# A change to a kernel

A Trainium2 kernel in Tile. Each change is traced through the code before it is run; then its result is given, and at the end why.

## The inputs

From the reference program:

~~~python
D_MODEL = 1024
BATCH = 1
SEQ = 2048
DEPTH = 1
DN_HEADS = 8
DN_HEAD_DIM = 128
DN_WIDTH = DN_HEADS * DN_HEAD_DIM
DN_CONV = 3
DN_CHUNK = 64
HY_WIDTH = 1024
HY_CONV = 3
HY_POS_DIM = 33
HY_FILTER_HIDDEN = 64
HY_MIN_DECAY = 3.07
HY_MAX_DECAY = 15.35
NORM_EPS = 1e-6
IN_SIZES = (3 * DN_WIDTH, DN_WIDTH, 2 * DN_HEADS, 2 * DN_HEADS,
            3 * HY_WIDTH, HY_WIDTH, 2 * D_MODEL)
IN_WIDTH = 4 * DN_WIDTH + 4 * DN_HEADS + 4 * HY_WIDTH + 2 * D_MODEL
kernel_name = "hybrid_gdn_hyena_parallel_encoder"
_drawn_inputs = setup_inputs
def setup_inputs(seed: int = 0) -> dict:
    key = jax.random.key(seed)
    ks = jax.random.split(key, 24)
    f32 = jnp.float32
    nrm = lambda k, shape, scale: jax.random.normal(k, shape, f32) * scale
    Dp = DEPTH
    x = jax.random.normal(ks[0], (BATCH, SEQ, D_MODEL), f32)
    norm_in_w = 1.0 + nrm(ks[1], (Dp, D_MODEL), 0.02)
    w_in = nrm(ks[2], (Dp, D_MODEL, IN_WIDTH), D_MODEL ** -0.5)
    dn_conv_w = nrm(ks[3], (Dp, DN_CONV, 3 * DN_WIDTH), DN_CONV ** -0.5)
    dn_a_log = jnp.log(jax.random.uniform(ks[4], (Dp, 2, DN_HEADS), f32, 1.0, 16.0))
    dt = jnp.exp(jax.random.uniform(ks[5], (Dp, 2, DN_HEADS), f32, math.log(1e-3), math.log(1e-1)))
    dn_dt_bias = dt + jnp.log(-jnp.expm1(-dt))
    dn_norm_w = 1.0 + nrm(ks[6], (Dp, DN_HEAD_DIM), 0.02)
    hy_conv_w = nrm(ks[7], (Dp, HY_CONV, 3 * HY_WIDTH), HY_CONV ** -0.5)
    hy_w1 = nrm(ks[8], (Dp, HY_POS_DIM, HY_FILTER_HIDDEN), HY_POS_DIM ** -0.5)
    hy_b1 = nrm(ks[9], (Dp, HY_FILTER_HIDDEN), 0.02)
    hy_w2 = nrm(ks[10], (Dp, HY_FILTER_HIDDEN, HY_FILTER_HIDDEN), HY_FILTER_HIDDEN ** -0.5)
    hy_b2 = nrm(ks[11], (Dp, HY_FILTER_HIDDEN), 0.02)
    hy_w3 = nrm(ks[12], (Dp, HY_FILTER_HIDDEN, 2 * HY_WIDTH), 0.1 * HY_FILTER_HIDDEN ** -0.5)
    hy_freq = 1.0 + nrm(ks[13], (Dp, HY_FILTER_HIDDEN), 0.02)
    base_decay = jnp.log(jnp.linspace(HY_MIN_DECAY, HY_MAX_DECAY, HY_WIDTH, dtype=f32))
    hy_log_decay = jnp.tile(base_decay, 2)[None, :] + nrm(ks[14], (Dp, 2 * HY_WIDTH), 0.05)
    hy_bias = nrm(ks[15], (Dp, HY_WIDTH), 0.1)
    w_dn_out = nrm(ks[16], (Dp, DN_WIDTH, D_MODEL), DN_WIDTH ** -0.5)
    w_hy_out = nrm(ks[17], (Dp, HY_WIDTH, D_MODEL), HY_WIDTH ** -0.5)
    w_out = nrm(ks[18], (Dp, D_MODEL, D_MODEL), D_MODEL ** -0.5)
    norm_out_w = 1.0 + nrm(ks[19], (D_MODEL,), 0.02)
    return {"x": x, "norm_in_w": norm_in_w, "w_in": w_in, "dn_conv_w": dn_conv_w,
            "dn_a_log": dn_a_log, "dn_dt_bias": dn_dt_bias, "dn_norm_w": dn_norm_w,
            "hy_conv_w": hy_conv_w, "hy_w1": hy_w1, "hy_b1": hy_b1, "hy_w2": hy_w2,
            "hy_b2": hy_b2, "hy_w3": hy_w3, "hy_freq": hy_freq, "hy_log_decay": hy_log_decay,
            "hy_bias": hy_bias, "w_dn_out": w_dn_out, "w_hy_out": w_hy_out, "w_out": w_out,
            "norm_out_w": norm_out_w}
def setup_inputs(seed=0):
    import zlib
    import numpy as np
    out = dict(_drawn_inputs(seed))
    spreads = {}
    factors = {'norm_in_w': 3.9,
     'dn_norm_w': 64.0,
     'hy_b1': 7.012,
     'hy_b2': 6.454,
     'hy_freq': 8.0,
     'norm_out_w': 8.045,
     'dn_a_log': 3.807,
     'dn_dt_bias': 2.7}
    for name, (base, spread) in spreads.items():
        noise = np.random.default_rng([zlib.crc32(name.encode()), seed]).standard_normal(out[name].shape)
        drawn = base * np.exp(spread * noise) if base else spread * noise
        out[name] = __import__('jax').numpy.asarray(drawn.astype(out[name].dtype))
    for name, factor in factors.items():
        out[name] = (out[name] * factor).astype(out[name].dtype)
    return out
~~~

## The kernel

This version passes the check below. Parts that the changes do not touch are left out, as marked.

~~~python
import math
from contextlib import ExitStack
from functools import partial
import numpy as np
import concourse.bacc as _bacc
import concourse.bass as bass
import concourse.tile as _tile
from concourse import mybir
from concourse.bass_utils import run_bass_kernel_spmd as _run
F32 = mybir.dt.float32
F32R = mybir.dt.float32r
AF = mybir.ActivationFunctionType
ALU = mybir.AluOpType
AX = mybir.AxisListType
PSUM = bass.MemoryType.PSUM
DRAM = bass.MemoryType.DRAM
L = 2048
D = 1024
H = 8
# ... lines 20 to 27 stand in the diff
    h = ((u + 0x7FF + ((u >> 12) & 1)) & np.uint32(0xFFFFF000)).view(np.float32)
    return [h, v - h]
def _fft_consts():
# ... lines 31 to 44 left out
    mi = np.zeros((32, 2, 64, 64, 2))
# ... lines 46 to 102 left out
    w3 = g(hy_w3)[0]
# ... lines 104 to 125 left out
def many(g, n):
    for i, _ in enumerate(g):
        if i % n == n - 1:
            yield
def pace(g, n, m):
    k = 0
    for i, _ in enumerate(g):
# ... lines 133 to 135 left out
class Ring:
    def __init__(self, pool, n, shape, dt, name):
        self.t = [pool.tile(shape, dt, name=f"{name}{i}") for i in range(n)]
        self.i = 0
    def next(self):
        t = self.t[self.i % len(self.t)]
        self.i += 1
        return t
class K:
    def __init__(self, nc, tc, A, out):
        self.nc, self.tc, self.A, self.out = nc, tc, A, out
        self.filler = iter(())
        self.later = []
    def load(self, out, in_):
        self.nc.sync.dma_start(out=out, in_=in_)
    def store(self, out, in_):
        self.nc.sync.dma_start(out=out, in_=in_)
    def split(self, h, l, src, eng_h=None, eng_l=None):
        nc = self.nc
        if eng_h == "act":
            nc.scalar.activation(h, src, AF.Copy)
        else:
            (eng_h or nc.vector).tensor_copy(h, src)
        (eng_l or nc.gpsimd).tensor_tensor(l, src, h.bitcast(F32), op=ALU.subtract)
    def mm3(self, ps, ah, al, bh, bl, first=True, last=True):
        nc = self.nc
        nc.tensor.matmul(ps, lhsT=ah, rhs=bh, start=first, stop=False)
        nc.tensor.matmul(ps, lhsT=ah, rhs=bl, start=False, stop=False)
        nc.tensor.matmul(ps, lhsT=al, rhs=bh, start=False, stop=last)
    def consts(self, pool, dram):
        nc, A = self.nc, self.A
        t = pool.tile([128, 6, 128], F32, name="masks")
        self.load(t, A["masks"])
        self.ms = [t[:, 0], t[:, 2]]
# ... lines 170 to 175 stand in the diff
        nc = self.nc
        P, N = y.shape
        k = pool.tile([P, N], F32, name="rk", tag=f"rk{P}")
# ... lines 179 to 188 left out
    def filt_hidden(self, pp, hd_dram):
        nc, tc, A = self.nc, self.tc, self.A
        N = 256
        with tc.tile_pool(name="fh", bufs=1, side="right") as cp:
# ... lines 193 to 206 left out
            for ck in range(L * 2 // N + 1):
# ... lines 208 to 216 left out
                if prev is not None:
                    p2 = pp.tile([128, N], F32, name="p2", tag="fb")
                    nc.tensor.matmul(p2, lhsT=w2, rhs=prev, start=True, stop=True)
                    y2 = cp.tile([128, N], F32, name="y2")
# ... lines 221 to 224 left out
                    for d in range(2):
                        ps_, cs = slice(64 * d, 64 * d + 64), slice(32 * d, 32 * d + 32)
# ... lines 227 to 232 left out
    def filt_taps(self, pp, hd_dram, rk_dram):
        nc, tc, A = self.nc, self.tc, self.A
        N = 256
        with tc.tile_pool(name="ft", bufs=1, side="right") as cp:
# ... lines 237 to 242 left out
            self.split(fkh, fkl, fk)
            prev = None
            for i in range(4 * 32 + 1):
                if i < 4 * 32:
# ... lines 247 to 253 stand in the diff
                        self.split(w3h, w3l, w3)
                        ld = cp.tile([128, N], F32, name="ld")
                        for r in range(4):
                            self.load(ld[32 * r:32 * r + 32], A["ld"][r % 2:r % 2 + 1, cs].broadcast_to([32, N]))
                        nc.scalar.activation(ld, ld, AF.Exp)
                    hd = cp.tile([128, 128], F32, name="hd", bufs=2)
                    self.load(hd, hd_dram[:, 128 * p:128 * p + 128])
                    hh = cp.tile([128, 128], F32R, name="hh", bufs=2)
                    hl = cp.tile([128, 128], F32R, name="hl", bufs=2)
# ... lines 263 to 274 stand in the diff
                    fl = cp.tile([128, N], F32R, name="fl", bufs=2)
                    self.split(fh, fl, f)
                if prev is not None:
# ... lines 278 to 284 stand in the diff
                    prev = (p, cs, fh, fl)
                yield
    def filt_freq(self, pp, rk_dram, kf_dram):
# ... lines 288 to 301 stand in the diff
                    h = cp.tile([128, N], F32R, name="h")
                    l = cp.tile([128, N], F32R, name="l")
# ... lines 304 to 310 stand in the diff
                    self.store(kf_dram[qs, :, qcs], ev)
                if i < 4 * 32:
                    prev = (s, cs, m, h, l)
                yield
    def conv_freq(self, pp, ru_dram, kf_dram, r2_dram):
        nc, tc, A = self.nc, self.tc, self.A
        sl = lambda t: t.rearrange("a (b s) c -> (a b) s c", s=32)
        ru, r2 = sl(ru_dram), sl(r2_dram)
        lo, hi = slice(0, 64), slice(64, 128)
        with tc.tile_pool(name="cf", bufs=2) as cp:
            prev = None
            for i in range(65):
                if i < 64:
                    s, c = i // 2, i % 2
                    cs = slice(512 * c, 512 * c + 512)
                    T = lambda n, dt=F32, b=1: cp.tile([128, 512], dt, name=n, bufs=b)
# ... lines 327 to 329 left out
                    raw = T("raw", b=2)
# ... lines 331 to 336 left out
                    else:
                        nc.gpsimd.memset(kk[:, 1], 0.0)
                        self.load(kk[lo, 0], kf_dram[s, lo, cs])
                        self.load(kk[64:65, 0], kf_dram[s, 64:65, cs])
                        self.load(kk[65:128, 0], kf_dram[s, 1:64, cs])
                        self.load(kk[1:64, 1], kf_dram[s, 65:128, cs])
                        self.load(kk[65:128, 1], kf_dram[s, 65:128, cs])
                    h, l = T("h", F32R, 3), T("l", F32R, 3)
# ... lines 345 to 351 stand in the diff
                    nc.gpsimd.tensor_tensor(y2, y2, kk[:, 1], op=ALU.mult)
                    nc.gpsimd.tensor_tensor(y, y, y2, op=ALU.add)
                    yh, yl = T("h", F32R, 3), T("l", F32R, 3)
                    self.split(yh, yl, y, eng_h="act", eng_l=nc.vector)
                if prev is not None:
# ... lines 357 to 363 stand in the diff
                    prev = (s, cs, m, yh, yl)
                yield
    def conv_back(self, pp, r2_dram, xz_dram, yg_dram):
        nc, tc, A = self.nc, self.tc, self.A
        with tc.tile_pool(name="cb", bufs=1) as cp:
            fi = cp.tile([128, 64], F32, name="fi")
            self.load(fi, A["fi"])
            for cb in range(8):
                xz = cp.tile([128, L], F32, name="xz")
                self.load(xz, xz_dram[cb])
# ... lines 374 to 380 stand in the diff
                        nc.tensor.matmul(ps[:, j], lhsT=r[:, j], rhs=fi, start=True, stop=True)
                    nc.vector.tensor_tensor(v(y), ps.rearrange("p a (u n) -> p (a u) n", n=32), v(xz), op=ALU.mult)
                    if g == 3:
                        self.store(yg_dram[cb], y)
                    yield
    def prep_h(self, xp, pp, nw, q):
        nc, A = self.nc, self.A
        ts_ = slice(256 * q, 256 * q + 256)
        S = [128, 4, 256]
# ... lines 390 to 399 left out
        ps = pp.tile([128, 256], F32, name="ss")
# ... lines 401 to 403 left out
        nc.scalar.activation(rb, ps, AF.Sqrt, scale=1.0 / D, bias=self.eps)
        nc.vector.reciprocal(rb, rb)
        for i in range(2):
            ks = slice(4 * i, 4 * i + 4)
# ... lines 408 to 411 left out
    def start(self, sz_dram):
        tc, A = self.tc, self.A
        with tc.tile_pool(name="x", bufs=1, side="right") as xp, tc.tile_pool(name="xw", bufs=4, side="right") as wp, \
                tc.tile_pool(name="xpp", bufs=2, space=PSUM) as pp, tc.tile_pool(name="xpj", bufs=3, space=PSUM) as pj:
# ... lines 416 to 418 left out
            for q in range(4):
# ... lines 420 to 423 left out
                if q < 2:
                    w.append(self.load_w(wp, A["wb"][24 + 2 * q + 1]))
                if q:
                    for h in range(4):
                        self.z_out(xp, h, q - 1, self.proj(pj, w[h], q - 1), sz_dram)
            for h in range(4):
# ... lines 430 to 447 stand in the diff
        ts_ = slice(512 * q, 512 * q + 512)
        for k in range(8):
            self.mm3(ps, w[0][:, k], w[1][:, k], self.hh[:, k, ts_], self.hl[:, k, ts_], k == 0, k == 7)
            if k in (2, 5, 7):
                next(self.filler, None)
# ... lines 453 to 459 left out
        nc.scalar.activation(out, ps, AF.Copy, scale=cw[:, 1:2])
# ... lines 461 to 472 left out
    def quarters(self, wp, pp, pool, src, cw, tag, done, w=None):
# ... lines 474 to 485 left out
    def hyena_in(self, wp, pp, tp, ru_dram, xz_dram):
        nc, tc, A = self.nc, self.tc, self.A
        cw = self.chy
        with tc.tile_pool(name="hy", bufs=1) as hp:
# ... lines 490 to 518 left out
                    pt = tp.tile([128, 4, 128], F32, name="pt")
# ... lines 520 to 524 left out
                    pt = tp.tile([128, 4, 128], F32, name="pt")
                    for j in range(4):
                        nc.tensor.matmul(pt[:, j], lhsT=fau[:, j % 2], rhs=ut[g // 2][:, 2 * (g % 2) + j // 2], start=True, stop=True)
                    ev = hp.tile([128, 4, 128], F32, name="ev", bufs=2)
# ... lines 529 to 557 left out
    def gates_in(self, pp, tp):
        nc, tc, A = self.nc, self.tc, self.A
        with tc.tile_pool(name="ba", bufs=2, side="right") as dp:
            raw = dp.tile([128, 8, 32], F32, name="baw", bufs=1)
# ... lines 562 to 567 left out
            for q in range(4):
                ps = pp.tile([64, 512], F32, name="pjb", tag="pj")
                for k in range(8):
                    for i, h in enumerate((self.hh, self.hl)):
# ... lines 572 to 574 left out
                bt = dp.tile([64, 512], F32, name="bt")
                nc.scalar.activation(bt, ps, AF.Copy)
# ... lines 577 to 588 stand in the diff
        with tc.tile_pool(name="di", bufs=2) as dp:
            def sums(h, j, sq, q):
                ps = tp.tile([128, 4], F32, name="pss", tag="pt")
                for c in range(4):
                    nc.tensor.matmul(ps[:, c:c + 1], lhsT=sq[:, 128 * c:128 * c + 128], rhs=self.ones[:, 0:1], start=True, stop=True)
# ... lines 594 to 596 left out
            def turn(h, r, q):
# ... lines 598 to 600 left out
                v = dp.tile([128, 4, 128], F32, name="sq")
                nc.vector.tensor_tensor(v, ps, self.kn[:, h, 4 * q:4 * q + 4].rearrange("p (a b) -> p a b", b=1).broadcast_to([128, 4, 128]), op=ALU.mult)
                put(h, 1, q, v)
                if q == 3:
                    ready(h)
# ... lines 606 to 615 stand in the diff
                put(h, (2, 0)[j], q, r.rearrange("p (c t) -> p c t", c=4))
                sq = dp.tile([128, 512], F32, name="sq")
                nc.gpsimd.tensor_tensor(sq, r, r, op=ALU.mult)
                self.later.append(partial(sums, h, j, sq, q))
            for h in range(H):
# ... lines 621 to 628 left out
    def gates_out(self, wp, pp, gt_dram):
        nc, tc, A = self.nc, self.tc, self.A
        with tc.tile_pool(name="go", bufs=2) as dp:
            for b in range(16):
                w = self.load_w(wp, A["wb"][64 + b])
                for q in range(4):
                    ps = self.proj(pp, w, q)
                    th = dp.tile([128, 512], F32, name="th")
                    nc.scalar.activation(th, ps, AF.Tanh, scale=0.5)
                    self.store(gt_dram[b, :, 512 * q:512 * q + 512], th)
    def gates_small(self, dp, pba):
        nc, A = self.nc, self.A
        V = nc.vector
        S = [128, NCH, 16]
# ... lines 643 to 647 left out
        nc.scalar.activation(e, e, AF.Exp, scale=-1.0)
# ... lines 649 to 652 left out
        V.tensor_tensor(self.beta, m, r, op=ALU.mult)
# ... lines 654 to 661 left out
        nc.scalar.activation(e, e, AF.Exp, scale=-1.0)
# ... lines 663 to 676 left out
        nc, A = self.nc, self.A
# ... lines 678 to 686 left out
    def delta_scalars(self, pool):
        S = [128, NCH, 16]
        self.mhalf = pool.tile([128, NCH], F32, name="mhalf")
# ... lines 690 to 696 stand in the diff
    def key_scalars(self, pool, h, j):
        nc = self.nc
        s = self.ss[:, j, h]
        nc.vector.tensor_scalar(s, s, EPS, None, op0=ALU.add)
# ... lines 701 to 703 left out
        rk = pool.tile([128, NCH], F32, name="rk")
        nc.vector.reciprocal(rk, s)
# ... lines 706 to 712 stand in the diff
        for g in range(4):
            cs = slice(4 * g, 4 * g + 4)
            col = lambda t, d: t[:, cs, 8 * d + h:8 * d + h + 1].broadcast_to(S4)
            kq, pk = [], []
            for n, i in (("ka", 0), ("qa", 2)):
                t = P.tile(S4, F32, name=n)
                self.load(t, kvq[h][cs, :, i].rearrange("c p t -> p c t"))
                kq.append(t)
            yield
            for r, n in enumerate("ab"):
                t = pp.tile(S4, F32, name="pk" + n, tag="f" + n)
                for j in range(4):
# ... lines 725 to 731 stand in the diff
                nc.tensor.matmul(pd, lhsT=self.ms[d], rhs=gm, start=True, stop=True)
                e = gm
                nc.scalar.activation(e, pd, AF.Exp)
                o = P.tile(S4, F32, name="co")
                nc.gpsimd.tensor_tensor(o, e, col(self.an, d), op=ALU.mult)
# ... lines 737 to 758 stand in the diff
            n = 31 - j
            t = P.tile([128, 240], F32, name="tm")
            tv = t[:, :n * j].rearrange("p (a b) -> p a b", b=j)
            nc.vector.tensor_tensor(tv, x[:, j + 1:, j:j + 1].broadcast_to([128, n, j]),
                                    x[:, j:j + 1, :j].broadcast_to([128, n, j]), op=ALU.mult)
            nc.vector.tensor_tensor(x[:, j + 1:, :j], x[:, j + 1:, :j], tv, op=ALU.add)
            if j % 3 == 0:
                yield
        nc.gpsimd.affine_select(x, x, pattern=[[1, 32], [-1, 32]], compare_op=ALU.is_gt, fill=0.0,
                                base=0, channel_multiplier=0)
# ... lines 769 to 847 stand in the diff
            for d in range(2):
                h, c = at(n, d)
                a = P.tile([128, 3, 128], F32, name=f"kvq{d}", bufs=3)
                self.load(a, kvq[h][c])
                b = P.tile([128, 2, 128], F32, name=f"ep{d}", bufs=3)
# ... lines 853 to 862 left out
        def finish(h, g, o, msq):
            cs = slice(4 * g, 4 * g + 4)
# ... lines 865 to 871 left out
            ps = pp.tile([128, 4, 128], F32, name="tr", tag="tr")
# ... lines 873 to 952 left out
        for _ in fin:
            pass
    def evac(self, o, i):
        self.ne = getattr(self, "ne", 0) + 1
        if self.ne % 2:
            self.nc.scalar.activation(o, i, AF.Copy)
        else:
# ... lines 960 to 970 stand in the diff
        N = ts_.stop - ts_.start
        r = []
        for cb in range(8):
            f = rp.tile([128, N], F32, name="rf", bufs=2)
            self.load(f, src[cb, :, ts_])
# ... lines 976 to 980 left out
    def dn_out(self, w, pp, og_dram, gt_dram, mh_dram):
        nc, tc = self.nc, self.tc
        with tc.tile_pool(name="ro", bufs=2) as rp:
            yield
            for q in range(4):
                ts_ = slice(512 * q, 512 * q + 512)
                r = self.rows(rp, og_dram, ts_, 10)
                for b in range(8):
                    gt = rp.tile([128, 512], F32, name="gt")
# ... lines 990 to 997 stand in the diff
            for _ in self.filler:
                pass
    def hy_out(self, wy, wo, pp, yg_dram, gt_dram, mh_dram):
        nc, tc, A = self.nc, self.tc, self.A
        N = 256
        with tc.tile_pool(name="rh", bufs=2) as rp:
            nw = rp.tile([128, D], F32, name="now", bufs=1)
            self.load(nw, A["nout"].broadcast_to([128, D]))
            def last(t, mh, ml):
                ts_ = slice(128 * t, 128 * t + 128)
                os_ = slice(128 * (t % 2), 128 * (t % 2) + 128)
                x = rp.tile([128, D], F32, name="x")
                self.load(x, A["x"][ts_])
                sq = rp.tile([128, 2], F32, name="sq")
                for c in range(2):
# ... lines 1013 to 1020 stand in the diff
                r = rp.tile([128, 1], F32, name="r")
                nc.vector.tensor_tensor(r, sq[:, 0:1], sq[:, 1:2], op=ALU.add)
                nc.scalar.activation(r, r, AF.Sqrt, scale=1.0 / D, bias=self.eps)
# ... lines 1024 to 1027 left out
            for e in range(L // N + 1):
                if e < L // N:
                    ts_ = slice(N * e, N * e + N)
                    r = self.rows(rp, yg_dram, ts_, 10)
                    mh = rp.tile([128, 8, N], F32R, name="mh")
                    ml = rp.tile([128, 8, N], F32R, name="ml")
                    for b in range(8):
                        gt = rp.tile([128, N], F32, name="gt")
                        self.load(gt, gt_dram[b, :, ts_])
                        ex = rp.tile([128, N], F32, name="ex")
# ... lines 1038 to 1044 stand in the diff
                if prev:
                    for t in range(2):
                        last(2 * (e - 1) + t, *prev)
                prev = (mh, ml)
    def run(self):
        nc, tc, A = self.nc, self.tc, self.A
        with tc.tile_pool(name="dr", bufs=1, space=DRAM) as dr, tc.tile_pool(name="c", bufs=1) as cp:
            T = lambda n, *s: dr.tile(list(s), F32, name=n)
            ru, rk, r2 = T("ru", 32, 128, D), T("rk", 32, 128, D), T("r2", 32, 128, D)
# ... lines 1054 to 1063 stand in the diff
            with ExitStack() as right:
                with tc.tile_pool(name="hT", bufs=1) as hp:
                    self.hh = hp.tile([128, 8, L], F32R, name="hh")
                    self.hl = hp.tile([128, 8, L], F32R, name="hl")
# ... lines 1068 to 1074 stand in the diff
                                    yield from self.filt_freq(fp, rk, kf)
                                self.filler = pace(filter1(), 3, 4)
                                self.hyena_in(wp, pp, tp, ru, xz)
                                for _ in self.filler:
                                    pass
                            self.delta_scalars(right.enter_context(tc.tile_pool(name="sc", bufs=1, side="right", **rt)))
# ... lines 1081 to 1087 stand in the diff
                        P = right.enter_context(tc.tile_pool(name="ch", bufs=1, side="right", **rt))
                        cps = right.enter_context(tc.tile_pool(name="chp", bufs=1, space=PSUM, **rt))
                        self.filler = many(self.chain(P, cps, kvq, ep, sz, og), 2)
                        self.gates_out(wp, pp, gt)
                        for _ in self.filler:
# ... lines 1093 to 1099 stand in the diff
                        yield from self.conv_back(fp, r2, xz, yg)
                    g = self.dn_out(w, pp, og, gt[0:8], mh)
                    next(g)
                    self.filler = conv()
# ... lines 1104 to 1110 stand in the diff
def kernel(**inputs):
    arrays = {**_arrange(**inputs), **_consts()}
    nc = _bacc.Bacc("TRN2", target_bir_lowering=False, num_devices=1)
    A = {n: nc.dram_tensor(f"in_{n}", list(a.shape), mybir.dt.from_np(a.dtype), kind="ExternalInput").ap()
# ... lines 1115 to 1120 left out
~~~

## The check

Each version is built for the chip and then run in the instruction-level simulator with its race detector on. The run must end, and the outputs must be finite and agree with the reference within bounds. A version can fail by a data race, a semaphore race, a deadlock, NaN or inf, wrong values, a read of memory that it has not written, or a refusal by the build. The simulator fills memory that was never written with NaN and refuses most reads of bytes that still belong to an earlier tile. Tile gives a tile its slot at its first write; tiles of one tag take their slots in the order in which the code first writes them, while other ready work may be reordered; a deadlock over slots is found when the kernel is built.

## Change 1, to the kernel above

~~~diff
--- before.py
+++ after.py
@@ -20,8 +20,8 @@
 NCH = 16
 EPS = 1e-6
 TWO_PI = 2.0 * math.pi
-CBLK = [[(slice(0, 64), slice(32, 128)), (slice(64, 96), slice(96, 128))],
-        [(slice(64, 128), slice(0, 96)), (slice(32, 64), slice(0, 32))]]
+PAIRS = [((0, 1), (2, 3)), ((1, 0), (3, 2))]
+HALF = (slice(0, 64), slice(64, 128))
 def _split(v):
     v = np.asarray(v, np.float32)
     u = v.view(np.uint32)
@@ -170,6 +170,8 @@
         self.mi = [t[:, 1], t[:, 3]]
         self.ones = t[:, 4]
         self.ident = t[:, 5]
+        self.fold = pool.tile([128, 64], F32, name="fold")
+        nc.vector.tensor_tensor(self.fold, self.ident[:, :64], self.ident[:, 64:], op=ALU.add)
         self.eps = pool.tile([128, 1], F32, name="eps")
         nc.vector.memset(self.eps, EPS)
     def sin(self, pool, y):
@@ -247,7 +249,7 @@
                     c, p = i // 32, i % 32
                     cs = slice(N * c, N * c + N)
                     if p == 0:
-                        w3 = cp.tile([128, N], F32, name="w3", tag="f")
+                        w3 = cp.tile([128, N], F32, name="w3", tag="f", bufs=2)
                         self.load(w3, A["w3"][:, cs])
                         w3h = cp.tile([128, N], F32R, name="w3h")
                         w3l = cp.tile([128, N], F32R, name="w3l")
@@ -263,12 +265,12 @@
                     self.split(hh, hl, hd)
                     pf = pp.tile([128, N], F32, name="pf", tag="fa")
                     self.mm3(pf, hh, hl, w3h, w3l)
-                    wn = cp.tile([128, N], F32, name="wn")
+                    wn = cp.tile([128, N], F32, name="wn", bufs=2)
                     nc.scalar.activation(wn, ld, AF.Exp, scale=tn[:, p:p + 1])
-                    f = cp.tile([128, N], F32, name="f")
+                    f = cp.tile([128, N], F32, name="f", bufs=2)
                     nc.vector.tensor_tensor(f, pf, wn, op=ALU.mult)
                     if p == 0:
-                        hb = cp.tile([1, N], F32, name="hb", tag="wn")
+                        hb = cp.tile([1, N], F32, name="hb", tag="wn", bufs=2)
                         self.load(hb, A["hb"][:, cs])
                         nc.vector.tensor_tensor(f[0:1], f[0:1], hb, op=ALU.add)
                     fh = cp.tile([128, N], F32R, name="fh", bufs=2)
@@ -278,7 +280,7 @@
                     qp, qcs, qh, ql = prev
                     pk = pp.tile([128, N], F32, name="pk", tag="fb")
                     self.mm3(pk, fkh, fkl, qh, ql)
-                    ev = cp.tile([128, N], F32, name="ev")
+                    ev = cp.tile([128, N], F32, name="ev", bufs=2)
                     nc.scalar.activation(ev, pk, AF.Copy)
                     self.store(rk_dram[qp, :, qcs], ev)
                 if i < 4 * 32:
@@ -288,14 +290,14 @@
         nc, tc, A = self.nc, self.tc, self.A
         rk = rk_dram.rearrange("a (b s) c -> (a b) s c", s=32)
         N = 256
-        with tc.tile_pool(name="kf", bufs=2, side="right") as cp:
+        with tc.tile_pool(name="kf", bufs=4, side="right") as cp:
             prev = None
             for i in range(4 * 32 + 1):
                 if i < 4 * 32:
                     s, c = i // 4, i % 4
                     cs = slice(N * c, N * c + N)
                     if c == 0:
-                        m = cp.tile([128, 2, 128], F32R, name="m")
+                        m = cp.tile([128, 2, 128], F32R, name="m", bufs=2)
                         nc.gpsimd.dma_start(out=m, in_=A["mbi"][s, :, 0:2])
                     raw = cp.tile([128, N], F32, name="raw")
                     self.load(raw, rk[:, s, cs])
@@ -304,7 +306,7 @@
                     self.split(h, l, raw)
                 if prev is not None:
                     qs, qcs, qm, qh, ql = prev
-                    pk = pp.tile([128, N], F32, name="pk", tag="fb")
+                    pk = pp.tile([128, N], F32, name="pk", tag="fa" if i % 2 else "fb")
                     self.mm3(pk, qm[:, 0], qm[:, 1], qh, ql)
                     ev = cp.tile([128, N], F32, name="ev")
                     nc.scalar.activation(ev, pk, AF.Copy)
@@ -345,7 +347,7 @@
                     self.split(h, l, raw, eng_l=nc.vector)
                     px = pp.tile([128, 512], F32, name="px", tag="fa")
                     self.mm3(px, m[:, 0], m[:, 1], h, l)
-                    y, y2 = T("y"), T("y2")
+                    y, y2 = T("y", b=2), T("y2", b=2)
                     nc.scalar.activation(y2[lo], px[hi], AF.Copy, scale=-1.0)
                     nc.scalar.activation(y2[hi], px[lo], AF.Copy)
                     nc.vector.tensor_tensor(y, px, kk[:, 0], op=ALU.mult)
@@ -357,7 +359,7 @@
                     qs, qcs, qm, qh, ql = prev
                     pi = pp.tile([128, 512], F32, name="pi", tag="fb")
                     self.mm3(pi, qm[:, 2], qm[:, 3], qh, ql)
-                    ev = cp.tile([128, 512], F32, name="ev", bufs=1)
+                    ev = cp.tile([128, 512], F32, name="ev")
                     nc.scalar.activation(ev, pi, AF.Copy)
                     self.store(r2[:, qs, qcs], ev)
                 if i < 64:
@@ -374,7 +376,7 @@
                 y = cp.tile([128, L], F32, name="y")
                 v = lambda t: t.rearrange("p (n b) -> p b n", b=64)[:, 16 * g:16 * g + 16]
                 for g in range(4):
-                    r = cp.tile([128, 8, 128], F32, name="r", bufs=2)
+                    r = cp.tile([128, 8, 128], F32, name="r", bufs=4)
                     self.load(r, r2_dram[8 * g:8 * g + 8, :, 128 * cb:128 * cb + 128].rearrange("a p c -> p a c"))
                     ps = pp.tile([128, 8, 64], F32, name="py", tag="fa")
                     for j in range(8):
@@ -430,18 +432,19 @@
                 self.z_out(xp, h, 3, self.proj(pj, w[h], 3), sz_dram)
     def z_out(self, pool, h, q, ps, sz_dram):
         nc = self.nc
-        th = pool.tile([128, 512], F32, name="th", bufs=1)
-        nc.scalar.activation(th, ps, AF.Tanh, scale=0.5)
-        r = pool.tile([128, 512], F32, name="r", bufs=2)
-        nc.vector.scalar_tensor_tensor(r, th, 1.0, ps, op0=ALU.add, op1=ALU.mult)
+        r = pool.tile([128, 512], F32, name="th", bufs=2)
+        nc.scalar.activation(r, ps, AF.Tanh, scale=0.5)
+        nc.vector.scalar_tensor_tensor(r, r, 1.0, ps, op0=ALU.add, op1=ALU.mult)
         nc.vector.tensor_scalar(r, r, self.dnw, None, op0=ALU.mult)
         self.store(sz_dram[h, :, 512 * q:512 * q + 512], r)
     def load_w(self, wp, src):
-        raw = wp.tile([128, 8, 128], F32, name="wraw", bufs=1)
-        self.load(raw, src)
         wh = wp.tile([128, 8, 128], F32R, name="wh")
         wl = wp.tile([128, 8, 128], F32R, name="wl")
-        self.split(wh, wl, raw)
+        for i in range(2):
+            ks = slice(4 * i, 4 * i + 4)
+            raw = wp.tile([128, 4, 128], F32, name="wraw", bufs=1)
+            self.load(raw, src[:, ks])
+            self.split(wh[:, ks], wl[:, ks], raw)
         return wh, wl
     def proj(self, pp, w, q):
         ps = pp.tile([128, 512], F32, name="pj")
@@ -577,12 +580,6 @@
                 for j in range(4):
                     nc.tensor.matmul(pba[:, 4 * q + j], lhsT=bt[:, 128 * j:128 * j + 128], rhs=i2, start=True, stop=True)
             self.gates_small(dp, pba)
-            for d in range(2):
-                ds_ = slice(8 * d, 8 * d + 8)
-                for m, o in ((self.mi[d], self.eg), (self.ms[d], self.es), (self.ones, self.gt)):
-                    ps = tp.tile([128, NCH, 8], F32, name="cs", tag="pt")
-                    nc.tensor.matmul(ps, lhsT=m, rhs=self.g[:, :, ds_], start=True, stop=True)
-                    nc.scalar.activation(o[:, :, ds_], ps, AF.Exp)
     def delta_in(self, wp, pp, tp, kvq, sz_dram, ready):
         nc, tc, A = self.nc, self.tc, self.A
         cw = self.cdn
@@ -606,10 +603,9 @@
             def put(h, w, q, t):
                 self.store(kvq[h][4 * q:4 * q + 4, :, w].rearrange("c p t -> p c t"), t)
             def done(h, j, q, o):
-                th = dp.tile([128, 512], F32, name="th", bufs=1)
-                nc.scalar.activation(th, o, AF.Tanh)
-                r = dp.tile([128, 512], F32, name="r")
-                nc.vector.scalar_tensor_tensor(r, th, 1.0, o, op0=ALU.add, op1=ALU.mult)
+                r = dp.tile([128, 512], F32, name="th")
+                nc.scalar.activation(r, o, AF.Tanh)
+                nc.vector.scalar_tensor_tensor(r, r, 1.0, o, op0=ALU.add, op1=ALU.mult)
                 if j == 2:
                     self.later.append(partial(turn, h, r, q))
                     return
@@ -690,7 +686,7 @@
         self.nc.vector.memset(self.mhalf, -0.5)
         self.phalf = pool.tile([128, NCH], F32, name="phalf")
         self.nc.vector.memset(self.phalf, 0.5)
-        for n in ("beta", "g", "eg", "gt", "an", "es"):
+        for n in ("beta", "g", "an"):
             setattr(self, n, pool.tile(S, F32, name=n))
         self.ss = pool.tile([128, 2, H, NCH], F32, name="ss")
         self.kn = pool.tile([128, H, NCH], F32, name="kn")
@@ -706,7 +702,7 @@
         for d in range(2):
             an = self.an[:, :, 8 * d + h]
             nc.vector.scalar_tensor_tensor(an, self.beta[:, :, 8 * d + h], -1.0, rk, op0=ALU.mult, op1=ALU.mult)
-    def corr(self, P, pp, h, kvq, dg, cdr, ep):
+    def corr(self, P, pp, h, kvq, dg, c32, c64, ep):
         nc = self.nc
         S4 = [128, 4, 128]
         blk = lambda b: slice(32 * b, 32 * b + 32)
@@ -725,7 +721,7 @@
                     nc.tensor.matmul(t[:, j], lhsT=kq[0][:, j], rhs=kq[r][:, j], start=True, stop=True)
                 pk.append(t)
             for d in range(2):
-                gm = P.tile(S4, F32, name="gm")
+                gm = P.tile(S4, F32, name="gm", bufs=2)
                 nc.gpsimd.tensor_tensor(gm, self.mi[d].rearrange("p (a b) -> p a b", a=1).broadcast_to(S4), col(self.g, d), op=ALU.mult)
                 yield
                 pd = pp.tile(S4, F32, name="pd", tag="fc")
@@ -737,22 +733,25 @@
                 nc.vector.tensor_tensor(o, pk[0], o, op=ALU.mult)
                 od = P.tile([128, 4, 32], F32, name="od")
                 for b in range(4):
-                    nc.gpsimd.tensor_copy(od[blk(b)], o[blk(b), :, blk(b)])
+                    nc.scalar.activation(od[blk(b)], o[blk(b), :, blk(b)], AF.Copy)
                 self.store(dg[d, cs].rearrange("c b j i -> (b j) c i"), od)
-                for rs, ks in CBLK[d]:
-                    self.store(cdr[d, rs, cs, ks], o[rs, :, ks])
+                for u, v in PAIRS[d]:
+                    self.store(c32[blk(u), cs, blk(v)], o[blk(u), :, blk(v)])
+                self.store(c64[HALF[d], cs, HALF[1 - d]], o[HALF[d], :, HALF[1 - d]])
                 sg = 1 - 2 * d
                 nc.gpsimd.affine_select(e, e, pattern=[[0, 4], [sg, 128]], compare_op=ALU.is_ge, fill=0.0,
                                         base=0, channel_multiplier=-sg)
                 nc.vector.tensor_tensor(e, pk[1], e, op=ALU.mult)
                 self.store(ep[d, cs, :, 1].rearrange("c p i -> p c i"), e)
                 yield
-    def invert32(self, P, dg, iv):
+    def invert32(self, P, dg, nf, tf):
         nc = self.nc
         lt = P.tile([128, 32, 32], F32, name="lt")
         x = P.tile([128, 32, 32], F32, name="xi")
-        for d, t in ((0, lt), (1, x)):
-            self.load(t[64 * d:64 * d + 64], dg[d].rearrange("c b j i -> (c b) j i"))
+        lanes = lambda t, p: t.rearrange("c (a p) r s -> p (c a) (r s)", p=2)[p]
+        for v in range(4):
+            d, p = v // 2, v % 2
+            self.load((lt, x)[d][32 * v:32 * v + 32].rearrange("p a b -> p (a b)"), lanes(dg[d], p))
         nc.vector.tensor_copy(x[0:64], lt[0:64].rearrange("p a b -> p b a"))
         yield
         for j in range(1, 31):
@@ -769,79 +768,106 @@
         nc.gpsimd.memset(x.rearrange("p a b -> p (a b)")[:, 0:1024:33], 1.0)
         xt = P.tile([128, 32, 32], F32, name="xt", tag="lt")
         nc.vector.tensor_copy(xt, x.rearrange("p a b -> p b a"))
-        for w, t in ((0, x), (1, xt)):
-            self.store(iv[w].rearrange("d c b r s -> (d c b) (r s)"), t.rearrange("p a b -> p (a b)"))
+        for v in range(4):
+            d, p = v // 2, v % 2
+            f = lambda t: t[32 * v:32 * v + 32].rearrange("p a b -> p (a b)")
+            self.store(lanes(nf[p ^ d], p), f((xt, x)[d]))
+            if p == d:
+                self.store(lanes(tf, p), f((x, xt)[d]))
         yield
-    def invert(self, P, pp, E, D64, iv, cdr, ep):
+    def invert(self, P, pp, Z, nf, tf, c32, c64, ep):
         nc = self.nc
         blk = lambda b: slice(32 * b, 32 * b + 32)
-        lo, hi = slice(0, 64), slice(64, 128)
-        for n in range(8):
-            d, g = n % 2, n // 2
+        pairs = PAIRS[0] + PAIRS[1]
+        lo, hi = HALF
+        G, ptw, p2w, T = Z
+        for g in range(4):
             cs = slice(4 * g, 4 * g + 4)
-            Ed, Dd = E[d], D64.next()
-            s64, t64 = (lo, hi) if d == 0 else (hi, lo)
-            prs = ((0, 1), (2, 3)) if d == 0 else ((1, 0), (3, 2))
-            Cd = P.tile([128, 4, 128], F32, name="C", bufs=2)
-            for rs, ks in CBLK[d]:
-                self.load(Cd[rs, :, ks], cdr[d, rs, cs, ks])
-            Ec, Dc = [P.tile([128, 4, 32], F32, name=n_) for n_ in ("Ec", "Dc")]
-            for t, w in ((Ec, 1 - d), (Dc, d)):
-                self.load(t, iv[w, d, cs].rearrange("c b r s -> (b r) c s"))
-            yield
-            for b in range(4):
-                nc.gpsimd.tensor_copy(Ed[blk(b), :, blk(b)], Ec[blk(b)])
-            for b in ((0, 1), (2, 3))[d]:
-                nc.gpsimd.tensor_copy(Dd[blk(b), :, 32 * (b % 2):32 * (b % 2) + 32], Dc[blk(b)])
-            pt = P.tile([128, 4, 32], F32, name="pt")
-            for s, t in prs:
-                ps = pp.tile([128, 4, 32], F32, name="l32", tag="lv")
-                for c in range(4):
-                    nc.tensor.matmul(ps[blk(t), c], lhsT=Cd[blk(s), c, blk(t)], rhs=Dc[blk(s), c], start=True, stop=True)
-                self.evac(pt[blk(t)], ps[blk(t)])
-            yield
-            for i, (s, t) in enumerate(prs):
-                ps = pp.tile([128, 4, 32], F32, name="l32", tag="lv")
-                for c in range(4):
-                    nc.tensor.matmul(ps[blk(s), c], lhsT=pt[blk(t), c], rhs=Ec[blk(t), c], start=True, stop=True)
-                self.evac(Ed[blk(s), :, blk(t)], ps[blk(s)])
-                if i == d:
-                    ps = pp.tile([128, 4, 32], F32, name="l32", tag="lv")
-                    for c in range(4):
-                        nc.tensor.matmul(ps[blk(t), c], lhsT=Ec[blk(t), c], rhs=pt[blk(t), c], start=True, stop=True)
-                    self.evac(Dd[blk(t), :, 32 * d:32 * d + 32], ps[blk(t)])
-            yield
-            p2 = P.tile([128, 4, 64], F32, name="p2")
+            Ca, Cb = [P.tile([128, 4, 128], F32, name=n) for n in ("Ca", "Cb")]
+            Dm, Em, Sm = [P.tile([128, 4, 32], F32, name=n) for n in ("Dm", "Em", "Sm")]
+            self.load(Ca, c32[:, cs])
+            self.load(Cb, c64[:, cs])
+            for t, f in ((Dm, tf), (Em, nf[1]), (Sm, nf[0])):
+                self.load(t, f[cs].rearrange("c b r s -> (b r) c s"))
+            yield
+            ps = pp.tile([128, 4, 32], F32, name="l32", tag="lv")
+            for c in range(4):
+                nc.tensor.matmul(ps[:, c], lhsT=Ca[:, c], rhs=Dm[:, c], start=True, stop=True)
+            for s, t in pairs:
+                self.evac(ptw[blk(t), :, blk(s)], ps[blk(t)])
+            for b, m in enumerate((Sm, Em, Em, Sm)):
+                self.evac(G[blk(b), :, blk(b)], m[blk(b)])
+            for b, m in enumerate((Em, Sm, Sm, Em)):
+                self.evac(T[blk(b), :, blk(b % 2)], m[blk(b)])
+            yield
+            ps = pp.tile([128, 4, 32], F32, name="l32", tag="lv")
+            for c in range(4):
+                nc.tensor.matmul(ps[:, c], lhsT=ptw[:, c], rhs=Em[:, c], start=True, stop=True)
+            for b, t, v in ((0, G, 1), (3, G, 2), (1, T, 0), (2, T, 1)):
+                self.evac(t[blk(b), :, blk(v)], ps[blk(b)])
+            yield
             ps = pp.tile([128, 4, 64], F32, name="l64", tag="lv")
             for c in range(4):
-                nc.tensor.matmul(ps[t64, c], lhsT=Cd[s64, c, t64], rhs=Dd[s64, c], start=True, stop=True)
-            self.evac(p2[t64], ps[t64])
+                nc.tensor.matmul(ps[:, c], lhsT=G[:, c], rhs=self.fold, start=True, stop=True)
+            D64 = P.tile([128, 4, 64], F32, name="D64")
+            self.evac(D64, ps)
             yield
             ps = pp.tile([128, 4, 64], F32, name="l64", tag="lv")
             for c in range(4):
-                nc.tensor.matmul(ps[s64, c], lhsT=p2[t64, c], rhs=Ed[t64, c, t64], start=True, stop=True)
-            self.evac(Ed[s64, :, t64], ps[s64])
-            self.store(ep[d, cs, :, 0].rearrange("c p i -> p c i"), Ed)
-            yield
-    def delta_prep(self, pp, kvq, dg, cdr, ep, iv, ready):
+                nc.tensor.matmul(ps[:, c], lhsT=Cb[:, c], rhs=D64[:, c], start=True, stop=True)
+            self.evac(p2w[hi, :, lo], ps[hi])
+            self.evac(p2w[lo, :, hi], ps[lo])
+            yield
+            ps = pp.tile([128, 4, 64], F32, name="l64", tag="lv")
+            for c in range(4):
+                nc.tensor.matmul(ps[:, c], lhsT=p2w[:, c], rhs=T[:, c], start=True, stop=True)
+            X = P.tile([128, 4, 64], F32, name="X")
+            self.evac(X, ps)
+            for d in range(2):
+                a, b = HALF[d], HALF[1 - d]
+                o = ep[d, cs, :, 0].rearrange("c p i -> p c i")
+                self.store(o[a, :, a], G[a, :, a])
+                self.store(o[a, :, b], X[a])
+                self.store(o[b, :, b], T[b])
+            yield
+    def delta_prep(self, pp, kvq, dg, c32, c64, ep, nf, tf, ready):
+        nc = self.nc
         with self.tc.tile_pool(name="co", bufs=1, side="right") as P:
-            E = [P.tile([128, 4, 128], F32, name=f"E{d}") for d in range(2)]
-            D64 = Ring(P, 2, [128, 4, 64], F32, "D")
-            for t in E + D64.t:
-                self.nc.gpsimd.memset(t, 0.0)
+            Z = [P.tile([128, 4, 128], F32, name=n) for n in ("G", "ptw", "p2w")]
+            Z.append(P.tile([128, 4, 64], F32, name="T"))
+            for t in Z:
+                nc.gpsimd.memset(t, 0.0)
+            for t in c32 + c64:
+                for g in range(4):
+                    self.store(t[:, 4 * g:4 * g + 4], Z[0])
+            for h in range(H):
+                for d in range(2):
+                    b, a = HALF[1 - d], HALF[d]
+                    for g in range(4):
+                        self.store(ep[h][d, 4 * g:4 * g + 4, b, 0, a].rearrange("c p i -> p c i"), Z[0][b, :, a])
             none = iter(())
+            n = len(c32)
             for h in range(H + 2):
                 while h < H and h not in ready:
                     yield
-                gs = [self.corr(P, pp, h, kvq, dg[h % 2], cdr[h], ep[h]) if h < H else none,
-                      self.invert32(P, dg[(h - 1) % 2], iv[h - 1]) if 1 <= h <= H else none,
-                      self.invert(P, pp, E, D64, iv[h - 2], cdr[h - 2], ep[h - 2]) if h >= 2 else none]
+                i, j, k = h, h - 1, h - 2
+                gs = [self.corr(P, pp, i, kvq, dg[i % 2], c32[i % n], c64[i % n], ep[i]) if i < H else none,
+                      self.invert32(P, dg[j % 2], nf[j % 2], tf[j % 2]) if 0 <= j < H else none,
+                      self.invert(P, pp, Z, nf[k % 2], tf[k % 2], c32[k % n], c64[k % n], ep[k]) if k >= 0 else none]
                 while gs:
                     gs = [g for g in gs if next(g, 1) is None]
                     yield
     def chain(self, P, pp, kvq, ep, sz_dram, og_dram):
         nc = self.nc
         N = H * NCH
+        for n in ("eg", "gt", "es"):
+            setattr(self, n, P.tile([128, NCH, 16], F32, name=n))
+        for d in range(2):
+            ds_ = slice(8 * d, 8 * d + 8)
+            for m, o in ((self.mi[d], self.eg), (self.ms[d], self.es), (self.ones, self.gt)):
+                ps = pp.tile([128, NCH, 8], F32, name="cs", tag="tr")
+                nc.tensor.matmul(ps, lhsT=m, rhs=self.g[:, :, ds_], start=True, stop=True)
+                nc.scalar.activation(o[:, :, ds_], ps, AF.Exp)
         ops, kts = {}, {}
         at = lambda n, d: (n // NCH, n % NCH if d == 0 else NCH - 1 - n % NCH)
         def fetch(n):
@@ -960,11 +986,13 @@
             self.nc.vector.tensor_copy(o, i)
     def out_w(self, wp, src):
         nc = self.nc
-        raw = wp.tile([128, 8, 128], F32, name="oraw", bufs=1)
-        self.load(raw.rearrange("p a b -> p (a b)") if len(src.shape) == 2 else raw, src)
-        h = wp.tile([128, 8, 128], F32R, name="owh")
-        l = wp.tile([128, 8, 128], F32R, name="owl")
-        self.split(h, l, raw, eng_l=nc.vector)
+        h = wp.tile([128, D], F32R, name="owh")
+        l = wp.tile([128, D], F32R, name="owl")
+        for i in range(2):
+            ks = slice(512 * i, 512 * i + 512)
+            raw = wp.tile([128, 512], F32, name="oraw", bufs=1)
+            self.load(raw, src[:, ks])
+            self.split(h[:, ks], l[:, ks], raw, eng_l=nc.vector)
         return h, l
     def rows(self, rp, src, ts_, n):
         nc = self.nc
@@ -990,8 +1018,9 @@
                     self.load(gt, gt_dram[b, :, ts_])
                     ps = pp.tile([128, 512], F32, name="pj")
                     for k in range(8):
-                        self.mm3(ps, w[b][0][:, k], w[b][1][:, k], r[k][0], r[k][1], k == 0, k == 7)
-                        if k in (3, 7):
+                        ks = slice(128 * k, 128 * k + 128)
+                        self.mm3(ps, w[b][0][:, ks], w[b][1][:, ks], r[k][0], r[k][1], k == 0, k == 7)
+                        if k in (2, 5, 7):
                             next(self.filler, None)
                     nc.vector.scalar_tensor_tensor(gt, gt, 1.0, ps, op0=ALU.add, op1=ALU.mult)
                     self.store(mh_dram[b, :, ts_], gt)
@@ -1013,8 +1042,7 @@
                     cs = slice(512 * c, 512 * c + 512)
                     ps = pp.tile([128, 512], F32, name="pf")
                     for k in range(8):
-                        v = [i.rearrange("p a b -> p (a b)")[:, cs] for i in wo[k]]
-                        self.mm3(ps, mh[:, k, os_], ml[:, k, os_], v[0], v[1], k == 0, k == 7)
+                        self.mm3(ps, mh[:, k, os_], ml[:, k, os_], wo[k][0][:, cs], wo[k][1][:, cs], k == 0, k == 7)
                     nc.vector.scalar_tensor_tensor(x[:, cs], ps, 0.5, x[:, cs], op0=ALU.mult, op1=ALU.add)
                     jk = rp.tile([128, 512], F32, name="jk", bufs=1)
                     nc.scalar.activation(jk, x[:, cs], AF.Square, accum_out=sq[:, c:c + 1])
@@ -1038,7 +1066,8 @@
                         self.load(ex, mh_dram[b, :, ts_])
                         ps = pp.tile([128, N], F32, name="pj")
                         for k in range(8):
-                            self.mm3(ps, wy[b][0][:, k], wy[b][1][:, k], r[k][0], r[k][1], k == 0, k == 7)
+                            ks = slice(128 * k, 128 * k + 128)
+                        self.mm3(ps, wy[b][0][:, ks], wy[b][1][:, ks], r[k][0], r[k][1], k == 0, k == 7)
                         nc.vector.scalar_tensor_tensor(gt, gt, 1.0, ps, op0=ALU.add, op1=ALU.mult)
                         nc.gpsimd.tensor_tensor(gt, gt, ex, op=ALU.add)
                         self.split(mh[:, b], ml[:, b], gt, eng_h="act", eng_l=nc.vector)
@@ -1054,10 +1083,10 @@
             xz, yg, og, sz = T("xz", 8, 128, L), T("yg", 8, 128, L), T("og", 8, 128, L), T("sz", 8, 128, L)
             mh, hd, gt, kf = T("mh", 8, 128, L), T("hd", 128, 4096), T("gt", 16, 128, L), T("kf", 32, 128, D)
             dg = [T(f"dg{i}", 2, NCH, 4, 32, 32) for i in range(2)]
+            nf, tf = [T(f"nf{i}", 2, NCH, 4, 32, 32) for i in range(2)], [T(f"tf{i}", NCH, 4, 32, 32) for i in range(2)]
+            c32, c64 = [[T(f"c{n}_{i}", 128, NCH, 128) for i in range(3)] for n in (32, 64)]
             kvq = [T(f"kvq{h}", NCH, 128, 3, 128) for h in range(H)]
             ep = [T(f"ep{h}", 2, NCH, 128, 2, 128) for h in range(H)]
-            ivd = [T(f"ivd{h}", 2, 2, NCH, 4, 32, 32) for h in range(H)]
-            cdr = [T(f"cdr{h}", 2, 128, NCH, 128) for h in range(H)]
             self.consts(cp, None)
             self.small_inputs(cp)
             rt = dict(reuse_waits="tile")
@@ -1068,7 +1097,7 @@
                     self.start(sz)
                     with tc.tile_pool(name="w", bufs=2, **rt) as wp, tc.tile_pool(name="pj", bufs=3, space=PSUM, **rt) as pp:
                         with tc.tile_pool(name="tp", bufs=1, space=PSUM, **rt) as tp:
-                            with tc.tile_pool(name="fp1", bufs=1, space=PSUM, **rt) as fp:
+                            with tc.tile_pool(name="fp1", bufs=2, space=PSUM, **rt) as fp:
                                 def filter1():
                                     yield from self.filt_hidden(fp, hd)
                                     yield from self.filt_taps(fp, hd, rk)
@@ -1081,7 +1110,7 @@
                             self.gates_in(pp, tp)
                             with tc.tile_pool(name="fp2", bufs=1, space=PSUM, **rt) as fp:
                                 ready = set()
-                                self.filler = many(self.delta_prep(fp, kvq, dg, cdr, ep, ivd, ready), 2)
+                                self.filler = many(self.delta_prep(fp, kvq, dg, c32, c64, ep, nf, tf, ready), 2)
                                 self.delta_in(wp, pp, tp, kvq, sz, ready.add)
                                 for _ in self.filler:
                                     pass
@@ -1093,7 +1122,7 @@
                             pass
                         right.close()
             with tc.tile_pool(name="ow", bufs=14, **rt) as wp:
-                w = [self.out_w(wp, A["wdn"][b]) for b in range(8)]
+                w = [self.out_w(wp, A["wdn"][b].rearrange("p a b -> p (a b)")) for b in range(8)]
                 with tc.tile_pool(name="opj", bufs=3, space=PSUM, **rt) as pp, tc.tile_pool(name="ofp", bufs=2, space=PSUM, **rt) as fp:
                     def conv():
                         yield from self.conv_freq(fp, ru, kf, r2)
@@ -1104,7 +1133,7 @@
                     for _ in g:
                         pass
             with tc.tile_pool(name="ow2", bufs=16, **rt) as wp:
-                wy = [self.out_w(wp, A["why"][b]) for b in range(8)]
+                wy = [self.out_w(wp, A["why"][b].rearrange("p a b -> p (a b)")) for b in range(8)]
                 wo = [self.out_w(wp, A["wo"][:, k]) for k in range(8)]
                 with tc.tile_pool(name="opj2", bufs=4, space=PSUM, **rt) as pp:
                     self.hy_out(wy, wo, pp, yg, gt[8:16], mh)
~~~

### Trace

**Step 1. Hunks in order.**
- `PAIRS`, `HALF` replace `CBLK`. `self.fold` [128,64] is added.
- `filt_taps`: `w3`, `wn`, `f`, `hb`, `ev` take `bufs=2`. `filt_freq`: pool 4 deep, `m` 2, `pk` alternates `fa`/`fb`.
- `conv_freq`: `y`, `y2`, `ev` two deep. `conv_back`: `r` 4.
- `z_out` and `done`: tanh in place, tag `th`. `load_w`: raw in two halves.
- `gates_in` loses the `eg`/`es`/`gt` block; `chain` gains it under PSUM tag `tr`.
- `corr`: `gm` two deep, `od` copied on ScalarE, stores to `c32`, `c64`.
- `invert32` stores `nf`, `tf`; `invert` is rewritten to serve both directions at once; `delta_prep` zeroes and rotates.
- `out_w`: flat 2-D weights in halves; `dn_out`, `last` and `hy_out` slice them by column.
- `run`: new DRAM tiles, `fp1` `bufs=2`, rearranged sources.

**Step 2. PSUM banks.** Does `fp1` at `bufs=2` fit? Its printed tags are `fa` and `fb`, so 4 banks; `pj` holds 3 and the printed `tp` tag `pt` holds 1, making 8. In `fp2` the tags `fa`, `fb`, `fc`, `lv` at one each give 4 + 3 + 1 = 8. The Trainium skill's PSUM page gives 8 banks per partition, so the printed tags fit. SBUF totals cannot be formed from the printed lines.

**Step 3. `invert32` lanes.** `lanes` turns a [16,4,32,32] array into, for parity p, 16·2 = 32 rows of 1024. v=0 is d=0, p=0 on partitions 0–31; v=3 is d=1, p=1 on 96–127. Direction 0 stays on partitions 0–63, which is what `x[0:64]` from `lt[0:64]` needs. Stores go to `nf[p ^ d]` as `xt` for d=0 and `x` for d=1, the orientations that the old `Ec` took from `iv[1 - d, d]`. `tf` takes `x` for d=0, p=0 and `xt` for d=1, p=1, matching the old `Dc`. All parities of `nf[0]`, `nf[1]` and `tf` are written: the four v cover (0,0), (1,1) for `nf[0]` and (0,1), (1,0) for `nf[1]`.

**Step 4. `invert` algebra.** Are the blocks paired correctly? `PAIRS[0]` has s = 0, 2 and `PAIRS[1]` has s = 1, 3; `tf` holds even blocks of direction 0 and odd blocks of direction 1, so `Dm` is the s inverse. The first product puts C[s,t]ᵀD[s] at rows t, and `ptw[blk(t), :, blk(s)]` receives it. The second gives rows s from `ptw[t,s]` and `Em[t]`. `G` diagonals (Sm, Em, Em, Sm) are blocks 0, 1 for d=0 and 2, 3 for d=1, with off blocks (0,1) and (3,2); the tuples `(0, G, 1), (3, G, 2)` agree. `T` off blocks are row 2 column 1 and row 1 column 0, also agreeing.

`G` as `lhsT` against `fold` gives the transposed 64-blocks. `Cb` then puts C[a,b]ᵀD64[a] at rows b, and `p2w[hi, :, lo]`, `p2w[lo, :, hi]` take them. The last product is rows a of X. The stores cover (a,a), (a,b) and (b,b); (b,a) is zeroed once in `delta_prep` from `Z[0][b, :, a]`, while `Z[0]` is still zero there.

**Step 5. Rotation.** Could a buffer be overwritten before its reader? At h=2, `corr` writes `c32[2]`, `invert32` uses `dg[1]`, `nf[1]`, and `invert` reads `nf[0]`, `c32[0]`. At h=5: `c32[2]` against `c32[0]` for k=3. At h=9 only `invert` with k=7 runs, on `nf[1]`, `c32[1]`. They are distinct within a trip, and DRAM tiles carry dependencies from one trip to the next. The blocks outside the pairs keep the zeros from `self.store(t[:, 4 * g:4 * g + 4], Z[0])`.

**Step 6. Moved gates.** `eg`, `gt`, `es` are now created at the head of `chain`, before `fetch`; `self.g` stays in pool `sc`, opened on `right` and closed after. No printed line reads `eg` before `chain`. Readers in omitted lines cannot be checked.

**Step 7. Small edits.** The in-place `scalar_tensor_tensor(r, r, 1.0, ps...)` has the same start and step for input and output. `load_w` fills ks 0–3 then 4–7, so `wh` and `wl` are complete. `out_w` fills columns 0–511 and 512–1023. ScalarE reads and writes SBUF in the `od` copy, which is legal. `od`'s four block copies cover 128 partitions.

**Step 8. Flat weights in `dn_out`.** `ks = slice(128 * k, 128 * k + 128)` and the `self.mm3` call both sit inside `for k in range(8)`. k=0 has `start=True`, k=7 has `stop=True`. Eight terms are summed. `last` likewise keeps its call in the loop.

**Step 9. Flat weights in `hy_out`.** The added lines are:
`for k in range(8):` / `ks = slice(128 * k, 128 * k + 128)` and, one level out, `self.mm3(ps, wy[b][0][:, ks], ..., r[k][0], r[k][1], k == 0, k == 7)`.
Is the product still summed over k? The loop body is only the slice. After it k = 7 and ks = 896:1024. One `mm3` is issued per b: three matmuls, with `first = (7 == 0)` False and `last` True. For e=0, b=0 the sum lacks k = 0 to 6; for e=3, b=4 and e=7, b=7 the same. `r[0]` to `r[6]` are split and never multiplied, so seven eighths of the Hyena projection is absent.

**Step 10. What is in the bank.** No matmul on this `ps` has `start=True`. The PSUM page says a matmul without `first_mm` adds where the written-bit is set and overwrites where it is clear. Earlier pools used these banks, so old results are likely added, and on later trips of the 4 `pj` slots the previous sum as well. Those are finite sums left by earlier matmuls, so NaN is not indicated. The matmul writes the tile before VectorE reads it, so that reader has an owner for the bytes; whether the simulator counts the accumulate itself as a read of another tile's data is not shown.

**Step 11. Reach.** `gt = (gt + 1) * ps`, then `+ ex`, is split into `mh`, `ml`, multiplied by `wo` in `last`, and added to x at 0.5 before the final norm. Each output row therefore carries the error, and the Hyena branch is not a negligible term.

**Step 12. Weighing.** The certain fault is the outdented `mm3` in `hy_out`: missing terms on every schedule, plus an accumulation that never starts. The inversion rewrite checks out by hand, and no race or slot cycle appeared. The likely result is a completed run with finite, wrong outputs. A refusal for the stale accumulate (G) is the main alternative.

Verdict before the run: it gives wrong values (chance of passing: 2 in 100).

### Result

The version read memory that it had not written, or went out of bounds.

~~~text
RuntimeError: Attempt to read data for psum tensor pj_34226 (id: 2100) accessed memory that's potentially conflicting with
  - pj_33851 (line 1019, 
~~~

## Trying a fix

Steps 9 and 10 found this fault. The message names PSUM tensor `pj_34226`, which fits the `pj` tile of `hy_out`, refused over bytes of `pj_33851` (line 1019, likely the `pj` tile of `dn_out`); the text is cut there. The repair has to put the `self.mm3` call back inside `for k in range(8):`.

~~~diff
--- before.py
+++ after.py
@@ -1068,5 +1068,5 @@
                         for k in range(8):
                             ks = slice(128 * k, 128 * k + 128)
-                        self.mm3(ps, wy[b][0][:, ks], wy[b][1][:, ks], r[k][0], r[k][1], k == 0, k == 7)
+                            self.mm3(ps, wy[b][0][:, ks], wy[b][1][:, ks], r[k][0], r[k][1], k == 0, k == 7)
                         nc.vector.scalar_tensor_tensor(gt, gt, 1.0, ps, op0=ALU.add, op1=ALU.mult)
                         nc.gpsimd.tensor_tensor(gt, gt, ex, op=ALU.add)
~~~

With the call in the loop, k = 0 starts the group with `start=True`, so the first matmul owns the bank and no older tile's bytes are accumulated onto; all eight terms are summed. Slots, pools and counts stay as they are. The run reached `hy_out`, so the build and most of the simulation had already gone through. What remains is a wrong value in the rewritten inversion that only the final comparison would show; the hand check of its blocks makes that unlikely. Chance of passing: 90 in 100.

The patched version passed the check.

By the hunk header `@@ -990,8 +1018,9 @@`, line 1019 is `ps = pp.tile([128, 512], F32, name="pj")` in `dn_out`, so the older tile of the message is that one. The pass confirms that the one outdented line caused the refusal, and it bears out the rest of change 1 as a whole within the check's bounds; no hunk was tested alone, and the patched version was not run on a chip. The patch cures the fault: the group starts at k = 0 and sums eight terms. It gives up nothing of the change. The calls in `dn_out` and `last` already sit inside their loops, so no other printed place needs mending.

## Why change 1 failed

A matmul with `start=False` adds where the written-bit is set, by the PSUM page, so its result depends on the bank's old contents. The check section says that most reads of bytes that still belong to an earlier tile are refused. Before change 1 the call stood inside the loop, and `k == 0` opened each group.

A chip would give wrong numbers with no error (not run): the k = 0 to 6 terms are missing, and stale sums are added wherever the bits are set.

The trace in hindsight. Steps 9 and 10 found the right lines, but step 10 closed badly. It said "old results are likely added" and then that whether the simulator counts the accumulate "as a read of another tile's data is not shown", and step 12 ranked wrong values first. The check section prints that the simulator "refuses most reads of bytes that still belong to an earlier tile", and the PSUM page makes an add onto a set bit depend on the old contents. Together they put a refusal ahead of wrong values: it would come at such an accumulate, before any output is compared. Step 10 itself had stated that earlier pools used these banks.

The recounts of steps 2 to 5 hold: 4 + 3 + 1 banks for the printed tags, 32 rows per lane, and the `% 3` rotation (k = 3 on `c32[0]` while h = 5 writes `c32[2]`). The missing terms named in step 9 are a real second fault on the same line; the patched version does not have it.

To carry over. When an edit moves a matmul call out of the loop whose index sets its start flag, evaluate that flag at the final index. If no matmul starts the group in a reused PSUM bank, the written-bits there are still set, and nothing else has written the new tile first, expect this simulator to refuse the accumulate's read of the older tile before any value is compared.
